# A change to a kernel

A Trainium2 kernel in Tile. Each change is traced through the code before it is run; then its result is given, and at the end why.

## The inputs

From the reference program:

~~~python
D_MODEL = 1024
BATCH = 1
SEQ = 256
DEPTH = 2
N_EVEN = (DEPTH + 1) // 2
N_ODD = DEPTH // 2
D_A = D_MODEL // 2
D_B = D_MODEL // 2
CONV_A = 31
CONV_B = 3
D_IN_EVEN = 2 * D_A + 3 * D_B
D_RNN = D_MODEL
RNN_BLOCK = 256
RNN_HEADS = D_RNN // RNN_BLOCK
CONV_C = 4
LRU_C = 8.0
N_EXPERTS = 16
N_EXPERT_GROUPS = 4
EXPERTS_PER_GROUP = N_EXPERTS // N_EXPERT_GROUPS
TOP_K = 2
D_EXPERT = D_MODEL
MOE_BLOCK = 128
LN_EPS = 1e-5
ALPHA = (2.0 * DEPTH) ** 0.25
BETA = (8.0 * DEPTH) ** -0.25
HEAD_DIM = 64
A_HEADS = 4
IDX_HEADS = 8
IDX_DIM = 64
DSA_TOPK_MAX = 256
DSA_IDX_SCALE = (IDX_HEADS ** -0.5) * (IDX_DIM ** -0.5)
B_HEADS = 4
MOBA_BLOCK = 256
MOBA_TOPK = 3
MOBA_Q_CHUNK = 64
C_HEADS = 8
Q_BLOCK = 128
D_FF = 2816
ROPE_THETA = 10000.0
RMS_EPS = 1e-6
A_WIDTH = A_HEADS * HEAD_DIM
B_WIDTH = B_HEADS * HEAD_DIM
C_WIDTH = C_HEADS * HEAD_DIM
MIX_WIDTH = A_WIDTH + B_WIDTH + C_WIDTH
IN_WIDTH = sum(IN_SIZES)
_drawn_inputs = setup_inputs
def setup_inputs(seed=0):
    out = dict(first_inputs(seed))
    for name, value in second_inputs(seed + 1).items():
        if name != "x":
            out[name + "_2"] = value
    return out
def setup_inputs(seed=0):
    import zlib
    import numpy as np
    out = dict(_drawn_inputs(seed))
    spreads = {}
    factors = {'even_a_ln_g': 2.682,
     'even_a_ln_b': 2.754,
     'odd_b_gate_a': 7.209,
     'odd_b_gate_x': 6.414,
     'a_q_norm_2': 6.952,
     'a_k_norm_2': 7.623,
     'b_q_norm_2': 7.714,
     'b_k_norm_2': 7.604,
     'c_q_norm_2': 6.119,
     'c_k_norm_2': 6.311}
    for name, (base, spread) in spreads.items():
        noise = np.random.default_rng([zlib.crc32(name.encode()), seed]).standard_normal(out[name].shape)
        drawn = base * np.exp(spread * noise) if base else spread * noise
        out[name] = __import__('jax').numpy.asarray(drawn.astype(out[name].dtype))
    for name, factor in factors.items():
        out[name] = (out[name] * factor).astype(out[name].dtype)
    return out
~~~

## The kernel

This version passes the check below. Parts that the changes do not touch are left out, as marked.

~~~python
from contextlib import ExitStack
import numpy as np
import concourse.bass as bass
import concourse.tile as tile
from concourse import mybir
F32 = mybir.dt.float32
F32R = mybir.dt.float32r
BF = mybir.dt.bfloat16
I32 = mybir.dt.int32
AF = mybir.ActivationFunctionType
OP = mybir.AluOpType
AX = mybir.AxisListType
PSUM = bass.MemoryType.PSUM
D = 1024
S = 256
KC = 8
D_FF = 2816
class Stream:
    def __init__(self, k):
        self.k, self.items, self.pools, self.free = k, [], {}, {}
        self.loaded, self.used, self.tiles, self.held, self.n = 0, 0, {}, [], 0
# ... lines 22 to 24 left out
    def add(self, items, where, extra=(), name=None):
# ... lines 26 to 31 left out
    def fill(self):
        while self.loaded < len(self.items):
            key, shape, parts, where = self.items[self.loaded]
# ... lines 35 to 57 left out
def cols(ap, c0, n, h=None):
# ... lines 59 to 77 left out
def rows(ap, r0, n):
    return ap[r0:r0 + n, :].rearrange("(c p) e -> p c e", p=128)
def split(k, w):
    nc = k.nc
    a, b = w.shape[1], w.shape[2]
    h, l = [k.split.tile([128, 1024], F32R, name=n)[:, :a * b].rearrange("p (a b) -> p a b", a=a) for n in ("wh", "wl")]
    with k.tc.high_priority(offset=k.prio):
        nc.scalar.activation(h, w, AF.Copy)
        nc.vector.tensor_tensor(l, w, h.bitcast(F32), OP.subtract)
# ... lines 87 to 92 left out
def transpose_half(k, src, xh, xl, tt, g):
    nc = k.nc
    p = k.ps.tile([128, 4, 128], F32, name="pB", bufs=4)
    for i in range(4):
        nc.tensor.transpose(p[:, i, :], src[:, i * 128:(i + 1) * 128], k.ident)
    h = xh[:, g * 4:g * 4 + 4, tt * 128:(tt + 1) * 128]
    l = xl[:, g * 4:g * 4 + 4, tt * 128:(tt + 1) * 128]
    nc.scalar.activation(h, p, AF.Copy)
    nc.vector.tensor_tensor(l, p, h.bitcast(F32), OP.subtract)
def rms_xT(k, x, gb):
    with k.tc.high_priority(offset=BPRIO):
        return rms_xT_(k, x, gb)
def rms_xT_(k, x, gb):
    nc = k.nc
    xh = k.act.tile([128, KC, S], F32R, name="xh")
    xl = k.act.tile([128, KC, S], F32R, name="xl")
    for tt in range(2):
        sq = [k.two.tile([128, 512], F32, name="sq", bufs=2) for _ in range(2)]
        ss = k.two.tile([128, 4], F32, name="ss", bufs=2)
# ... lines 112 to 115 left out
        nc.vector.tensor_scalar(ss[:, 2:3], ss[:, 2:3], 1.0 / D, 1e-6, OP.mult, OP.add)
        nc.gpsimd.tensor_tensor(ss[:, 3:4], ss[:, 2:3], k.mhalf, OP.pow)
        for g in range(2):
            e = slice(g * 512, (g + 1) * 512)
            nc.vector.scalar_tensor_tensor(sq[g], x[:, tt, e], ss[:, 3:4], gb[:, e], OP.mult, OP.mult)
# ... lines 121 to 133 left out
def stationary(k, key, xh, xl, nf, tag="pB"):
    P = [k.ps.tile([128, 2, S], F32, name=tag, bufs=4) for _ in range((nf + 1) // 2)]
    st = min(4, 1024 // (nf * 128))
    for half in range(2):
        v = k.ws.get(key + (half,))
        for c0 in range(0, 4, st):
            h, l = split(k, v[:, c0:c0 + st, :])
            for i in range(st):
                c = half * 4 + c0 + i
                for f in range(nf):
                    mm3(k, P[f // 2][:, f % 2, :], h[:, i, f * 128:(f + 1) * 128],
                        l[:, i, f * 128:(f + 1) * 128], xh[:, c, :], xl[:, c, :],
                        c == 0 and f % 2 == 0, c == KC - 1, skip_group_check=True)
        k.ws.done()
    return P
def ffn(k, tag, x, gb):
    with k.tc.tile_pool(name="ffn" + tag, bufs=2) as pool:
        return ffn_(k, tag, x, gb, pool)
def ffn_(k, tag, x, gb, pool):
    nc = k.nc
    k.prio = PRIOS["f"]
    xh, xl = rms_xT(k, x, gb)
    ng = 6
    nf = lambda g: 4 if g < 5 else 2
    Y = [[k.ps.tile([128, 512], F32, name="pA", bufs=4) for _ in range(2)] for _ in range(2)]
    H = {}
    def mm(g, f, tt, n, w, last=False):
# ... lines 161 to 174 left out
    def down_last():
        T = []
        for g in (ng - 2, ng - 1):
            for i in range(nf(g) // 2):
                v = k.ws.get((tag, "d", g, i))
                T += [(g, 2 * i + f, split(k, v[:, f:f + 1, :])) for f in range(2)]
        for tt in range(2):
            for n in range(2):
                for j, (g, f, w) in enumerate(T):
                    mm(g, f, tt, n, w, j == len(T) - 1)
# ... lines 185 to 187 left out
        for _ in range(len(T) // 2):
            k.ws.done()
    for g in range(ng):
        G = stationary(k, (tag, "g", g), xh, xl, nf(g))
# ... lines 192 to 196 left out
        for i in range(nf(g) // 2):
# ... lines 198 to 200 left out
            nc.scalar.activation(hh[:, 2 * i:2 * i + 2], s, AF.Copy)
            nc.vector.tensor_tensor(hl[:, 2 * i:2 * i + 2], s, hh[:, 2 * i:2 * i + 2].bitcast(F32),
                                    OP.subtract)
        H[g] = (hh, hl)
    down_last()
# ... lines 206 to 219 stand in the diff
    k.nc.sync.dma_start(b, k.rows_d[r:r + 1, :n].to_broadcast([128, n]))
    return b
H_W = [
    ("iq", [(384, 512)]),
# ... lines 224 to 238 left out
def moving(k, key, xh, xl, n):
    P = [k.ps.tile([128, 512], F32, name="pA", bufs=4) for _ in range(2)]
    for half in range(2):
        v = k.ws.get(key + (half,))
        for c0 in range(0, 4, 2):
            h, l = split(k, v[:, c0:c0 + 2, :])
            for i in range(2):
                c = half * 4 + c0 + i
                for tt in range(2):
                    t = slice(tt * 128, (tt + 1) * 128)
                    mm3(k, P[tt][:, :n], xh[:, c, t], xl[:, c, t], h[:, i, :], l[:, i, :], c == 0, c == KC - 1)
# ... lines 250 to 274 left out
def rope(k, pool, src, H, C, Sn, out, tmpn="rp"):
    nc = k.nc
    b = pool.tile([128, 8, 64], F32, name=tmpn, bufs=1)[:, :H]
    bc = lambda t: t[:, None, :].to_broadcast([128, H, t.shape[1]])
# ... lines 279 to 282 left out
def head_rstd(k, pool, src, H, rs, scl=None):
# ... lines 284 to 288 left out
    nc.gpsimd.tensor_tensor(rs, rs, k.mhalf[:, 0:1].to_broadcast([128, H]), OP.pow)
def heads_T(k, src, dst, tt):
    nc = k.nc
    H = src.shape[1]
    p = k.ps.tile([128, 4, 128], F32, name="pB", bufs=4)
    for j in range(H // 2):
        nc.tensor.transpose(p[:, j, :], src[:, 2 * j:2 * j + 2, :], k.ident)
    nc.scalar.activation(dst[:, :, tt * 128:(tt + 1) * 128], p[:, :H // 2], AF.Copy)
def qk(k, qT, kT, j0, qt, shared, nb=None):
    nc = k.nc
    n = (qt + 1) * 128
    P = [k.ps.tile([128, 2, S], F32, name="pB", bufs=4) for _ in range(2)]
    for j in range(2):
        for s in range(2):
            r = slice(64 * s, 64 * s + 64)
            o = P[s][:, j, :n]
            nc.tensor.matmul(o, qT[r, j0 + j, qt * 128:(qt + 1) * 128],
                             kT[r, 0 if shared else j0 + j, :n], start=j == 0, stop=nb is None,
                             skip_group_check=True)
    if nb is not None:
        for j in range(2):
            for s in range(2):
                h = 2 * (j0 + j) + s
                nc.tensor.matmul(P[s][:, j, :n], k.ident[:8, h:h + 1].to_broadcast([8, 128]), nb[:, :n],
                                 start=False, stop=True, skip_group_check=True)
    return P
def softmax_pv(k, pool, P, qt, masks, scl, V, O, j0, shared):
# ... lines 316 to 332 left out
    for kt in range(qt + 1):
        pp = k.ps.tile([128, 4, 128], F32, name="pB", bufs=4)
        for h in range(4):
            nc.tensor.transpose(pp[:, h, :], sm[:, h, kt * 128:(kt + 1) * 128], k.ident)
        nc.scalar.activation(pt[:, kt], pp, AF.Copy)
    for j in range(2):
        for kt in range(qt + 1):
            for s in range(2):
                h = 2 * j + s
                v = V[:, kt, 0 if shared else 2 * (j0 + j) + s, :]
                nc.tensor.matmul(O[j0 + j][64 * s:64 * s + 64, qt * 128:(qt + 1) * 128], v, pt[:, kt, h, :],
                                 start=kt == 0, stop=kt == qt, skip_group_check=True)
def hybrid(k, tag, x, gb, prm, cs):
    nc, tc = k.nc, k.tc
    with tc.tile_pool(name="hyb" + tag, bufs=1) as pool:
        def new(shape, name, dt=F32, bufs=1):
            return pool.tile(shape, dt, name=name, bufs=bufs)
# ... lines 350 to 363 left out
        for tt in range(2):
# ... lines 365 to 375 left out
        for tt in range(2):
# ... lines 377 to 398 left out
        pc = k.ps.tile([128, 512], F32, name="pB", bufs=4)
        nc.tensor.matmul(pc[:8, :S], lf[:, 0], k.upto, start=True, stop=False, skip_group_check=True)
        nc.tensor.matmul(pc[:8, 128:S], lf[:, 1], k.upto[:, :128], start=False, stop=True, skip_group_check=True)
        nck = new([8, S], "nck")
        nc.scalar.activation(nck, pc[:8, :S], AF.Copy, scale=-1.0)
        amask = new([128, 2, S], "amask")
        for qt in range(2):
# ... lines 406 to 429 left out
            nc.vector.tensor_scalar(am, wk[:, :n], -3.2e38, NEG, OP.is_gt, OP.mult)
            nc.vector.tensor_tensor(amask[:, qt, d], amask[:, qt, d], k.causal, OP.min)
        OH = new([128, 8, S], "oh", F32R)
        OL = new([128, 8, S], "ol", F32R)
        def out_split(c, o):
            nc.scalar.activation(OH[:, c], o, AF.Copy)
            nc.vector.tensor_tensor(OL[:, c], o, OH[:, c].bitcast(F32), OP.subtract)
        def attend(c0, qT, kT, j0, mask, scl, V, shared, nb=None, gate=None):
            po = k.ps.tile([128, 2, S], F32, name="pB", bufs=4)
# ... lines 439 to 452 left out
        T = {}
        for nm, gi in (("cq", 4), ("ck", 5)):
            P = moving(k, (tag, nm), xh, xl, 512)
            T[nm] = new([128, 4, S], "T4", bufs=2)
            for tt in range(2):
# ... lines 458 to 463 left out
                nc.vector.tensor_tensor(r, src, rs[:, :, None].to_broadcast([128, 8, 64]), OP.mult)
                nc.gpsimd.tensor_tensor(r, r, prm[:, None, gi * 64:gi * 64 + 64].to_broadcast([128, 8, 64]),
                                        OP.mult)
                heads_T(k, r, T[nm], tt)
        P = moving(k, (tag, "cv"), xh, xl, 512)
        cv = new([128, 2, 8, 64], "cv")
        for tt in range(2):
            nc.scalar.activation(cv[:, tt], hd(P[tt], 0, 8), AF.Copy)
        G = stationary(k, (tag, "cg"), xh, xl, 4, "pA")
# ... lines 473 to 476 left out
        for j0 in (0, 2):
            attend(4 + j0, T["cq"], T["ck"], j0, cm, None, cv, False, nck, [sg[:, j0], sg[:, j0 + 1]])
# ... lines 479 to 482 left out
        for tt in range(2):
# ... lines 484 to 489 left out
            nc.vector.tensor_tensor(r[:, 4:], r[:, 4:], rsb[:, tt, 4:, None].to_broadcast([128, 4, 64]), OP.mult)
# ... lines 491 to 494 left out
        for tt in range(2):
            nc.scalar.activation(bv[:, tt], hd(P[tt], 0, 4), AF.Copy)
# ... lines 497 to 500 left out
        out_proj(k, (tag, "o"), OUT_CH, OH, OL, 4, end)
    return x
ALPHA = 4.0 ** 0.25
NE = 16
CAP = 64
def layer_norm(k, z, gb, bb):
    with k.tc.high_priority(offset=BPRIO):
        return layer_norm_(k, z, gb, bb)
def layer_norm_(k, z, gb, bb):
    nc = k.nc
    for tt in range(2):
# ... lines 512 to 518 left out
        for g in range(2):
            y = z[:, tt, g * 512:(g + 1) * 512]
            e = slice(g * 512, (g + 1) * 512)
            nc.vector.scalar_tensor_tensor(y, y, mv[:, 0:1], gb[:, e], OP.subtract, OP.mult)
            nc.vector.scalar_tensor_tensor(y, y, mv[:, 3:4], bb[:, e], OP.mult, OP.add)
    return z
def moe_items(tag, w1, w3, w2):
    out = []
    for e in range(NE):
# ... lines 528 to 557 stand in the diff
                 (("lg", NE), ("pr", NE), ("sc", 8), ("sums", 24), ("gs", 11), ("gw", 11), ("gn", 4), ("g8", 8),
                  ("pm", NE + 6), ("wk", NE + 6), ("m8", 8), ("r8", 8), ("st", 12), ("mv", 6), ("c", NE))}
            for n, c0 in (("gs", 4), ("g8", 1), ("pm", NE), ("r8", 2)):
                v.memset(t[n][:, c0:], -5.0)
            self.T.append(t)
        self.M, self.G, self.POS = (k.one.tile([128, 2, NE], F32, name=n) for n in ("M", "G", "POS"))
        self.one = small(1, "one")
    def half(self, tt, n, rows):
# ... lines 566 to 568 left out
        t = self.T[tt]
        e = slice(n * 512, (n + 1) * 512)
        v.bn_stats(t["st"][:, n * 6:n * 6 + 6], z[:, tt, e])
        p = k.ps.tile([128, 4, 128], F32, name="pB", bufs=4)
        for i in range(4):
            nc.tensor.transpose(p[:, i, :], z[:, tt, (n * 4 + i) * 128:(n * 4 + i + 1) * 128], k.ident)
        nc.scalar.activation(self.xT[tt][:, n * 4:n * 4 + 4], p, AF.Copy)
        if n == 0 and tt == 0:
            self.pp = k.ps.tile([128, 5, NE], F32, name="pB", bufs=4)
        pl = self.pp[:, 3 + tt]
        for c in range(n * 4, n * 4 + 4):
            last = nc.tensor.matmul(pl, self.xT[tt][:, c], self.W[:, c], start=c == 0, stop=c == KC - 1,
                                    skip_group_check=True)
# ... lines 582 to 589 left out
        with k.tc.high_priority(offset=CPRIO):
# ... lines 591 to 593 left out
        zh, zl = self.zh, self.zl = [k.act.tile([128, 2, D], F32R, name=n) for n in ("xh", "xl")]
        for i in range(2):
            for g in range(2):
                e = slice(g * 512, (g + 1) * 512)
                y = z[:, i, e]
                m = self.T[i]["mv"]
                v.tensor_scalar(y, y, m[:, 0:1], m[:, 3:4], OP.subtract, OP.mult)
                with k.tc.issue_after(self.T[0]["exp"].ins), k.tc.issue_after(pow_.ins):
                    nc.scalar.activation(zh[:, i, e], y, AF.Copy)
                    nc.gpsimd.tensor_tensor(zl[:, i, e], y, zh[:, i, e].bitcast(F32), OP.subtract)
        with k.tc.high_priority(offset=CPRIO):
# ... lines 605 to 610 left out
        gb, bb = rows
        with k.tc.issue_after(last.ins):
            for i in range(2):
                for g in range(2):
                    e = slice(g * 512, (g + 1) * 512)
                    y = z[:, i, e]
                    v.scalar_tensor_tensor(y, y, ALPHA, gb[:, e], OP.mult, OP.mult)
                    v.scalar_tensor_tensor(y, bb[:, e], ALPHA, y, OP.mult, OP.add)
# ... lines 619 to 627 stand in the diff
        v = nc.vector
        t = self.T[tt]
        lg, pr, sc, sums, gs, gw, gn, g8, pm, wk, m8, r8, _, mv, c = list(t.values())[:15]
        q = lambda a: a.rearrange("p (g e) -> p g e", e=4)
# ... lines 632 to 646 left out
        v.tensor_scalar(gn, gw[:, 0:4], -9.0, -1.0, OP.is_equal, OP.add)
        v.tensor_tensor(q(pm[:, :NE]), gn[:, :, None].to_broadcast([128, 4, 4]), q(pr), OP.add)
        v.max(m8, pm[:, :NE])
        v.tensor_copy(r8[:, 0:2], m8[:, 0:2])
        v.match_replace(wk, r8, pm, -9.0)
        v.tensor_scalar(self.M[:, tt], wk[:, :NE], -9.0, None, OP.is_equal)
        v.tensor_tensor(sc[:, 6:7], m8[:, 0:1], m8[:, 1:2], OP.add)
        v.reciprocal(sc[:, 6:7], sc[:, 6:7])
        v.scalar_tensor_tensor(self.G[:, tt], pm[:, :NE], sc[:, 6:7], self.M[:, tt], OP.mult, OP.mult)
    def slots(self, tt):
        k = self.k
        nc = k.nc
# ... lines 659 to 666 stand in the diff
    for tt in range(2):
        nc.tensor.matmul(pp[:, 2], ones, M[:, tt], start=tt == 0, stop=tt == 1, skip_group_check=True)
    F = pool.tile([128, 3, NE], F32, name="F")
    cnt = pool.tile([128, NE], F32, name="cnt")
    nc.vector.tensor_copy(cnt, pp[:, 2])
    for i in range(3):
        nc.vector.tensor_scalar(F[:, i], cnt, float(CAP * (i + 1)), None, OP.is_gt)
    O = pool.tile([128, 3 * NE], F32, name="O")
    Ff = F.rearrange("p a b -> p (a b)")
    nc.vector.tensor_tensor_scan(O, k.upto[:, 128:128 + 3 * NE], Ff, 0.0, OP.mult, OP.add)
    nx = pool.tile([1, 1], I32, name="nx")
    nc.vector.tensor_copy(nx, O[0:1, 3 * NE - 1:])
    return Ff, O, nx
def gather(k, route, oh, n, out):
    xth, xtl = route.zh, route.zl
    gain, bias = (k.cp[c][:, route.l] for c in ("ln1_g", "ln1_b"))
    nc = k.nc
    per = 512 // n
    P = [k.ps.tile([128, per, n], F32, name="pA", bufs=4) for _ in range(KC // per)]
    for tt in range(2):
        for c in range(KC):
            o = P[c // per][:, c % per]
            f = slice(c * 128, (c + 1) * 128)
            nc.tensor.matmul(o, xth[:, tt, f], oh[tt], start=c % per == 0 and tt == 0, stop=False,
                             skip_group_check=True)
            nc.tensor.matmul(o, xtl[:, tt, f], oh[tt], start=False, stop=tt == 1, skip_group_check=True)
    for c in range(KC):
        nc.scalar.activation(out[:, c], P[c // per][:, c % per], AF.Identity, scale=gain[:, c:c + 1],
                             bias=bias[:, c:c + 1])
def expert(k, pool, xg, pos, gate, acc, get, done):
    nc = k.nc
    pst = k.ps.tile([128, S], F32, name="pB", bufs=4)
    for tt in range(2):
        nc.tensor.transpose(pst[:, tt * 128:(tt + 1) * 128], pos[tt].to_broadcast([128, 128]), k.ident)
    st = pool.tile([128, S], F32, name="st", bufs=1)
    nc.vector.tensor_scalar(st, pst, k.slot, None, OP.is_equal)
    Hs = {}
    for nm in "13":
        h = Hs[nm] = k.ps.tile([128, 512], F32, name="pB", bufs=4)
        for i in range(4):
            v = get(nm, i)
            for q in range(2):
                c = 2 * i + q
                for j in range(2):
                    nc.tensor.matmul(h[64 * j:64 * j + 64], xg[:, c], v[:, q, j * 512:(j + 1) * 512],
                                     start=c == 0, stop=c == KC - 1, skip_group_check=True)
            done()
    hb = pool.tile([128, 512], F32, name="hb", bufs=1)
    nc.scalar.activation(hb, Hs["1"], AF.Silu)
    nc.vector.tensor_tensor(hb, hb, Hs["3"], OP.mult)
    pt = k.ps.tile([128, 4, 128], F32, name="pB", bufs=4)
    for i in range(4):
        nc.tensor.transpose(pt[:, i], hb[:, i * 128:(i + 1) * 128], k.ident)
    hT = pool.tile([128, 4, 2, 64], F32, name="hT", bufs=1)
    nc.scalar.activation(hT.rearrange("p a b c -> p a (b c)"), pt, AF.Copy)
    y = k.ps.tile([128, 512], F32, name="pB", bufs=4)
    for i in range(4):
        v = get("2", i)
        for q in range(2):
            f = 2 * i + q
            for j in range(2):
# ... lines 728 to 734 stand in the diff
        for j in range(2):
            r = slice(64 * j, 64 * j + 64)
            nc.tensor.matmul(po[j], st[r, tt * 128:(tt + 1) * 128], ys[r], start=True, stop=True)
        for j in range(2):
            e = slice(j * 512, (j + 1) * 512)
            nc.vector.scalar_tensor_tensor(acc[:, tt, e], po[j], gate[tt], acc[:, tt, e], OP.mult, OP.add)
def moe(k, tag, x, route, rows, w1, w3, w2, ov_at=5):
    nc, tc = k.nc, k.tc
    with ExitStack() as ctx, ExitStack() as ctx_c:
        pool = ctx.enter_context(tc.tile_pool(name="moe" + tag, bufs=1, reuse_waits="tile"))
        ring_c = ctx_c.enter_context(tc.tile_pool(name="ringC" + tag, bufs=NC, side="right", reuse_waits="tile"))
        k.ws.pool("C", ring_c, NC)
        xgp = [pool]
        M, G, POS, pp = route.M, route.G, route.POS, route.pp
        acc = x
        def pick(e):
# ... lines 751 to 758 stand in the diff
        F, O, nx = overflow_blocks(k, pool, M, pp)
        def overflow(pool):
            n = nc.values_load(nx[0:1, 0:1], min_val=0, max_val=7)
            ctr = pool.tile([128, 1], F32, name="ctr")
            nc.vector.memset(ctr, 1.0)
            with tc.If(n > 0):
                with tc.For_i(0, n):
                    t = lambda nm, sh: pool.tile(sh, F32, name="v" + nm, bufs=1)
                    sel, b48, e16 = t("sel", [128, 48]), t("b48", [128, 48]), t("e16", [128, NE])
                    sc = t("sc", [128, 8])
                    nc.vector.scalar_tensor_tensor(sel, O, ctr, F, OP.is_equal, OP.mult)
# ... lines 770 to 778 left out
                    p16 = t("p16", [128, 2, NE])
                    oh = pool.tile([128, 2, CAP], F32R, name="voh")
                    for tt in range(2):
                        nc.vector.tensor_tensor(p16[:, tt], POS[:, tt], e16, OP.mult)
                        nc.vector.tensor_reduce(sc[:, 2 + tt:3 + tt], p16[:, tt], AX.X, OP.add)
                        nc.vector.tensor_tensor(sc[:, 2 + tt:3 + tt], sc[:, 2 + tt:3 + tt], sc[:, 1:2], OP.subtract)
                        nc.vector.tensor_tensor(p16[:, tt], G[:, tt], e16, OP.mult)
                        nc.vector.tensor_reduce(sc[:, 4 + tt:5 + tt], p16[:, tt], AX.X, OP.add)
                        nc.vector.tensor_tensor(oh[:, tt], k.iota64, sc[:, 2 + tt:3 + tt].to_broadcast([128, CAP]),
                                                OP.is_equal)
                    xg = pool.tile([128, KC, CAP], F32, name="vxg")
                    gather(k, route, [oh[:, 0], oh[:, 1]], CAP, xg)
                    er = nc.sync.value_load(ei[0:1, 0:1], min_val=0, max_val=NE - 1)
                    def get(nm, i):
                        src = {"1": w1, "3": w3, "2": w2}[nm]
                        v = pool.tile([128, 2, D], F32, name="vw", bufs=1)
# ... lines 795 to 797 left out
                    expert(k, pool, xg, [sc[:, 2:3], sc[:, 3:4]], [sc[:, 4:5], sc[:, 5:6]], acc, get,
                           lambda: None)
        for e in range(NE):
            if e == 2:
                k.ws.free["C"] = 0
# ... lines 803 to 816 stand in the diff
def even_items(tag, w_in, w_out):
    out = []
    for nm, c in (("av", 0), ("ag", 512), ("bc", 1536), ("bx", 2048), ("bb", 1024)):
        out += col_items((tag, nm), w_in, [(c, 512)])
# ... lines 821 to 830 left out
def x_T(k, x):
    xh = k.act.tile([128, KC, S], F32R, name="xh")
    xl = k.act.tile([128, KC, S], F32R, name="xl")
    with k.tc.high_priority(offset=BPRIO):
        for tt in range(2):
# ... lines 836 to 838 left out
def out_proj(k, key, order, hh, hl, tail, end):
    Y = [[k.ps.tile([128, 512], F32, name="pA", bufs=4) for _ in range(2)] for _ in range(2)]
# ... lines 841 to 852 left out
    T = []
    for i in range(8 - tail, 8, 2):
        v = k.ws.get(key + (i // 2,))
        T += [(i + q, split(k, v[:, q:q + 1, :])) for q in range(2)]
    for tt in range(2):
        for n in range(2):
            for i, w in T:
# ... lines 860 to 864 left out
def mix_out(k, key, order, hh, hl, x, l, pool, rows, xT):
    r = Route(k, pool, x, l, xT)
    def end(tt, n, y):
        e = slice(n * 512, (n + 1) * 512)
        k.nc.vector.scalar_tensor_tensor(x[:, tt, e], x[:, tt, e], ALPHA, y, OP.mult, OP.add)
        r.half(tt, n, rows)
    k.nc.scalar.activation(r.one, hh[:, order[-1], 0:1].bitcast(F32), AF.Exp, scale=0.0)
    out_proj(k, key, order, hh, hl, TAIL, end)
    return r
def even_mixer(k, tag, x, xt, rows, cp, pool):
    nc, tc = k.nc, k.tc
    with tc.tile_pool(name="split" + tag, bufs=SB) as k.split:
        k.prio = PRIOS["e"]
        xh = k.act.tile([128, KC, S], F32R, name="xh")
        xl = k.act.tile([128, KC, S], F32R, name="xl")
        with tc.high_priority(offset=BPRIO):
            for c in range(0, KC, 2):
                h = xh[:, c:c + 2]
                nc.scalar.activation(h, xt[:, c:c + 2], AF.Copy)
                nc.vector.tensor_tensor(xl[:, c:c + 2], xt[:, c:c + 2], h.bitcast(F32), OP.subtract)
# ... lines 885 to 889 left out
        for j in range(NDG):
            nc.gpsimd.tensor_scalar(dg[:, j], k.ident, cp["a_dw"][:, 2, j:j + 1], None, OP.mult)
# ... lines 892 to 901 left out
        for j in range(31):
            for c in range(2):
                if c and j >= ND1:
                    continue
                w = cp["a_dw"][:, c, j:j + 1]
                if j == 0:
                    nc.vector.tensor_scalar(a[:, c], ap[:, c, j:j + S], w, cp["a_b"][:, c:c + 1], OP.mult, OP.add)
                else:
                    nc.vector.scalar_tensor_tensor(a[:, c], ap[:, c, j:j + S], w, a[:, c], OP.mult, OP.add)
        def tap(c, j):
            t = pool.tile([128, S], F32, name="tap", bufs=3)
            nc.scalar.activation(t, ap[:, c, j:j + S], AF.Copy, scale=cp["a_dw"][:, c, j:j + 1])
            nc.gpsimd.tensor_tensor(a[:, c], a[:, c], t, OP.add)
# ... lines 915 to 921 stand in the diff
        nc.scalar.activation(a[:, 2], pc, AF.Identity, bias=cp["a_b"][:, 2:3])
        for j in range(NDG, 31):
            tap(2, j)
        for j in range(ND1, 31):
            tap(1, j)
        C = stationary(k, (tag, "bc"), xh, xl, 4, "pA")
        for i in range(2):
            nc.scalar.activation(bc[:, 2 * i:2 * i + 2], C[i], AF.Copy)
# ... lines 930 to 932 left out
        for c in range(4):
            for j in range(3):
                w = cp["b_dw"][:, c, j:j + 1]
# ... lines 936 to 939 left out
        B = stationary(k, (tag, "bb"), xh, xl, 4, "pA")
        rows = [load_row(k, pool.tile([128, D], F32, name=n), r) for n, r in zip(("ap", "bp"), rows)]
        hh = k.act.tile([128, KC, S], F32R, name="xh")
        hl = k.act.tile([128, KC, S], F32R, name="xl")
        for i in range(2):
            s = slice(2 * i, 2 * i + 2)
            o = slice(4 + 2 * i, 6 + 2 * i)
            nc.vector.tensor_tensor(bc[:, s], B[i], bc[:, s], OP.mult)
            nc.scalar.activation(hh[:, o], bc[:, s], AF.Copy)
            nc.vector.tensor_tensor(hl[:, o], bc[:, s], hh[:, o].bitcast(F32), OP.subtract)
        pm = k.ps.tile([128, S], F32, name="pB", bufs=4)
        for c in range(4):
            nc.tensor.matmul(pm, mean512, a[:, c], start=c == 0, stop=c == 3)
        for c in range(4):
            nc.vector.tensor_tensor(a[:, c], a[:, c], pm, OP.subtract)
        pv = k.ps.tile([128, 8], F32, name="pB", bufs=4)
# ... lines 956 to 961 left out
        for tt in range(2):
            for c in range(4):
                nc.tensor.matmul(pv[:, tt:tt + 1], sq[c][:, tt * 128:(tt + 1) * 128], mean512[:, 0:1],
                                 start=c == 0, stop=c == 3, skip_group_check=True)
        rs = pool.tile([128, 2], F32, name="rs")
        nc.vector.tensor_scalar(rs, pv[:, 0:2], 1e-5, None, OP.add)
        nc.gpsimd.tensor_tensor(rs, rs, k.mhalf.to_broadcast([128, 2]), OP.pow)
        pr = k.ps.tile([128, S], F32, name="pB", bufs=4)
        for tt in range(2):
            nc.tensor.transpose(pr[:, tt * 128:(tt + 1) * 128], rs[:, tt:tt + 1].to_broadcast([128, 128]), k.ident)
        for c in range(4):
            nc.vector.tensor_tensor(a[:, c], a[:, c], pr, OP.mult)
            nc.scalar.activation(a[:, c], a[:, c], AF.Silu, scale=cp["a_g"][:, c:c + 1], bias=cp["a_lb"][:, c:c + 1])
            nc.scalar.activation(hh[:, c], a[:, c], AF.Copy)
            nc.vector.tensor_tensor(hl[:, c], a[:, c], hh[:, c].bitcast(F32), OP.subtract)
        xT = pool.tile([128, 2, KC, 128], F32, name="a")
        return mix_out(k, (tag, "o"), [4, 5, 6, 7, 0, 1, 2, 3], hh, hl, x, 0, pool, rows, [xT[:, 0], xT[:, 1]])
def odd_mixer(k, tag, x, rows, cp):
    nc, tc = k.nc, k.tc
    with tc.tile_pool(name="odd" + tag, bufs=1) as pool, tc.tile_pool(name="split" + tag, bufs=SB) as k.split:
        k.prio = PRIOS["o"]
        xh, xl = x_T(k, x)
        xr = pool.tile([128, KC, S], F32, name="xr")
        gate = {nm: pool.tile([128, KC, S], F32, name=nm) for nm in ("ga", "gx")}
        xp = pool.tile([128, KC, 3 + S], F32, name="xp")
        nc.gpsimd.memset(xp[:, :, :3], 0.0)
        sp = pool.tile([128, 8], F32, name="sp")
        l1 = log1p_exp_neg_abs(k, pool, cp["lam"], 8)
        nc.vector.tensor_scalar(sp, cp["lam"], -1.0, 0.0, OP.mult, OP.max)
# ... lines 991 to 994 left out
        for t in (2, 3):
            U = stationary(k, (tag, t), xh, xl, 4)
            for c in range((t - 2) * 4, (t - 2) * 4 + 4):
                u = U[c % 4 // 2][:, c % 2]
                nc.scalar.activation(xp[:, c, 3:], u, AF.Copy)
                nc.scalar.activation(xr[:, c], u, AF.Identity, scale=cp["c_dw"][:, c, 3:4], bias=cp["c_b"][:, c:c + 1])
                for j in (2, 1, 0):
                    nc.vector.scalar_tensor_tensor(xr[:, c], xp[:, c, j:j + S], cp["c_dw"][:, c, j:j + 1], xr[:, c],
                                                   OP.mult, OP.add)
        for nm, b in (("ga", cp["g_a"]), ("gx", cp["g_x"])):
            g = gate[nm]
            v = k.ws.get((tag, nm))
            for h in range(4):
                p = k.ps.tile([128, 2, S], F32, name="pB", bufs=4)
                for j in range(2):
                    for i in range(2):
                        nc.tensor.matmul(p[:, j], v[:, 2 * h + i, j * 128:(j + 1) * 128], xr[:, 2 * h + i],
                                         start=i == 0 and j == 0, stop=i == 1, skip_group_check=True)
# ... lines 1013 to 1017 left out
        th = pool.tile([128, KC, 3 + S], F32, name="xp")[:, :, :S]
        with k.tc.high_priority(offset=OPRIO):
            for c in range(0, KC, 2):
# ... lines 1021 to 1027 left out
            for c in range(0, KC, 2):
# ... lines 1029 to 1033 left out
        hh = pool.tile([128, KC, S], F32R, name="ga")
        hl = pool.tile([128, KC, S], F32R, name="gx")
        for t in (0, 1):
            U = stationary(k, (tag, t), xh, xl, 4)
            for i in range(2):
# ... lines 1039 to 1042 left out
                nc.scalar.activation(hh[:, s], g, AF.Copy)
                nc.vector.tensor_tensor(hl[:, s], g, hh[:, s].bitcast(F32), OP.subtract)
        gb = pool.tile([128, 2, D], F32, name="xp")
        rows = [load_row(k, gb[:, i], r) for i, r in enumerate(rows)]
        xT = pool.tile([128, 2, KC, 128], F32, name="xr")
        return mix_out(k, (tag, "o"), list(range(8)), hh, hl, x, 1, pool, rows, [xT[:, 0], xT[:, 1]])
def warm(k, n):
    p = k.ps.tile([128, 128], F32, name="pB", bufs=4)
    ones = k.upto[:, 128:]
    for i in range(n):
        k.nc.tensor.matmul(p, ones, ones, start=True, stop=True)
def consts(k, pool):
    nc = k.nc
    jp = pool.tile([128, 128], I32, name="ap")
    nc.gpsimd.iota(jp, pattern=[[1, 128]], base=0, channel_multiplier=-1)
    def new(name, n, pool=k.const):
        t = pool.tile([128, n], F32, name=name)
        setattr(k, name, t)
        return t
    def ramp(t, pattern, base, cm=0):
        nc.gpsimd.iota(t, pattern=pattern, base=base, channel_multiplier=cm, allow_small_or_imprecise_dtypes=True)
    nc.vector.memset(new("upto", 256)[:, 128:], 1.0)
# ... lines 1065 to 1071 stand in the diff
    for j in range(2):
        ramp(k.slot[64 * j:64 * j + 64], [[0, 1]], 1, 1)
    ramp(new("ecode", 48, k.one).rearrange("p (a b) -> p a b", b=NE), [[0, 3], [1, NE]], 0)
    ramp(new("bcode", 48, k.one).rearrange("p (a b) -> p a b", b=NE), [[CAP, 3], [0, NE]], CAP)
def masks(k):
    v = k.nc.vector
    jp = k.two.tile([128, 128], I32, name="jp")
    k.nc.gpsimd.iota(jp, pattern=[[1, 128]], base=0, channel_multiplier=-1)
    k.causal01, k.causal2, k.later = (k.two.tile([128, n], F32, name=nm)
                                      for nm, n in (("causal01", 128), ("causal2", 256), ("later", 128)))
    v.tensor_scalar(k.causal01, jp, 0.0, None, OP.is_le)
    v.memset(k.causal2[:, :128], 0.0)
    k.causal = k.causal2[:, 128:]
    v.tensor_scalar(k.causal, jp, 0.0, NEG, OP.is_gt, OP.mult)
    v.tensor_scalar(k.later, jp, 0.0, -3e38, OP.is_gt, OP.mult)
# ... lines 1087 to 1096 stand in the diff
XL = ["gpsimd", "gpsimd", "vector", "vector"]
NDG = 16
SB = 3
NWARM = 10
NWARM2 = 9
ND1 = 25
# ... lines 1103 to 1108 stand in the diff
    nc = k.nc = tc.nc
    k.tc = tc
    with ExitStack() as ctx:
        def pool(name, bufs=1, **kw):
            return ctx.enter_context(tc.tile_pool(name=name, bufs=bufs, **kw))
        k.const = pool("const")
        k.act = pool("act")
# ... lines 1116 to 1122 stand in the diff
        for name, sh in COLS:
            n = int(np.prod(sh))
# ... lines 1125 to 1131 stand in the diff
        ws.add(first, one)
        ws.add(moe_items("m0", d["moe_w1"][0], d["moe_w3"][0], d["moe_w2"][0]), one, EXTRA, "C")
        ws.add(odd_items("o", d["odd_w_in"][0], d["odd_w_gate_a"][0], d["odd_w_gate_x"][0], d["odd_w_out"][0]), one)
        ws.add(moe_items("m1", d["moe_w1"][1], d["moe_w3"][1], d["moe_w2"][1]), one, EXTRA, "C")
        for l in range(2):
            ws.add(ffn_items(f"f{l}", d["ffn1_w_gate_2"][l], d["ffn1_w_up_2"][l], d["ffn1_w_down_2"][l]), "A")
            ws.add(hyb_items(f"h{l}", d["w_in_2"][l], d["w_out_2"][l]), "A")
            ws.add(ffn_items(f"g{l}", d["ffn2_w_gate_2"][l], d["ffn2_w_up_2"][l], d["ffn2_w_down_2"][l]), "A")
        with tc.tile_pool(name="one", bufs=1) as k.one, tc.tile_pool(name="ringB", bufs=NB) as ringB:
            ws.pools["B"], ws.free["B"] = ringB, NB
# ... lines 1142 to 1147 stand in the diff
                for c in range(4):
                    if c % 2 == 0:
# ... lines 1150 to 1156 stand in the diff
            with tc.high_priority():
                consts(k, ep)
            for l in range(2):
                ln1 = R_LN1 + l, R_LN1 + 2 + l
                if l == 0:
                    with even:
                        r = even_mixer(k, "e", x, xt, ln1, cp, ep)
                else:
                    r = odd_mixer(k, "o", x, ln1, cp)
                x = moe(k, f"m{l}", x, r, (R_LN2 + l, R_LN2 + 2 + l), d["moe_w1"][l], d["moe_w3"][l], d["moe_w2"][l])
        k.two = pool("two")
        k.split = pool("split2", SB2)
        def gain(r, get=load_row):
# ... lines 1170 to 1175 stand in the diff
            x = ffn(k, f"f{l}", x, gs.pop(0))
            gs.append(gain(R_F2 + l))
            x = hybrid(k, f"h{l}", x, gs.pop(0), prm, cs)
            if l == 0:
                gs.append(gain(R_F1 + 1))
            x = ffn(k, f"g{l}", x, gs.pop(0))
        ov = out.rearrange("o (t p) d -> p (o t) d", p=128)
        for tt in range(2):
            nc.scalar.dma_start(ov[:, tt], x[:, tt])
_BIG = ["x", "xt", "even_w_in", "even_w_out", "odd_w_in", "odd_w_gate_a", "odd_w_gate_x", "odd_w_out",
        "moe_w1", "moe_w3", "moe_w2", "ffn1_w_gate_2", "ffn1_w_up_2", "ffn1_w_down_2", "w_in_2", "w_out_2",
        "ffn2_w_gate_2", "ffn2_w_up_2", "ffn2_w_down_2"]
# ... lines 1188 to 1195 stand in the diff
    tap = lambda w: w.T.reshape(-1, 128, w.shape[0]).transpose(1, 0, 2).reshape(128, -1)
    inv = (np.float32(1) / np.float32(10000) ** (np.arange(0, 64, 2, dtype=np.float32) / np.float32(64)))
    ang = np.arange(S, dtype=np.float32)[:, None] * inv.astype(np.float32)[None]
    c, s = np.cos(ang), np.sin(ang)
    cs = np.stack([np.concatenate([c, c], 1), np.concatenate([-s, s], 1)], 1)
    cs = cs.reshape(2, 128, 2, 64).transpose(1, 0, 2, 3).reshape(128, -1)
    cols_ = np.concatenate([
        tap(i["even_a_dw"][0]), col(i["even_a_dw_b"][0]), col(i["even_a_ln_g"][0]), col(i["even_a_ln_b"][0]),
        tap(i["even_b_dw"][0]), tap(i["odd_c_dw"][0]), col(i["odd_c_dw_b"][0]), col(i["odd_b_gate_a"][0]),
# ... lines 1205 to 1220 stand in the diff
    nc = _bacc.Bacc("TRN2", target_bir_lowering=False, num_devices=1)
    ins = {f"in_{n}": a for n, a in arrays(inputs).items()}
    d = {n[3:]: nc.dram_tensor(n, a.shape, mybir.dt.from_np(a.dtype), kind="ExternalInput").ap()
         for n, a in ins.items()}
    out = nc.dram_tensor("out_0", (1, S, D), F32, kind="ExternalOutput").ap()
# ... lines 1226 to 1229 left out
~~~

## The check

Each version is built for the chip and then run in the instruction-level simulator with its race detector on. The run must end, and the outputs must be finite and agree with the reference within bounds. A version can fail by a data race, a semaphore race, a deadlock, NaN or inf, wrong values, a read of memory that it has not written, or a refusal by the build. The simulator fills memory that was never written with NaN and refuses most reads of bytes that still belong to an earlier tile. Tile gives a tile its slot at its first write; tiles of one tag take their slots in the order in which the code first writes them, while other ready work may be reordered; a deadlock over slots is found when the kernel is built.

## Change 1, to the kernel above

~~~diff
--- before.py
+++ after.py
@@ -206,14 +206,13 @@
     return x
 def bcast_row(k, b, r):
     nc = k.nc
-    n = b.shape[1]
     nr = k.rows.shape[0]
-    for i in range((n + 511) // 512):
-        m = min(512, n - 512 * i)
-        p = k.ps.tile([128, 512], F32, name="pB", bufs=4)
-        nc.tensor.matmul(p[:, :m], k.ident[:nr, 2 * r + i:2 * r + i + 1].to_broadcast([nr, 128]), k.rows[:, :m],
-                         start=True, stop=True)
-        nc.scalar.activation(b[:, 512 * i:512 * i + m], p[:, :m], AF.Copy)
+    for h in range(2):
+        p = k.ps.tile([128, 4, 128], F32, name="pB", bufs=4)
+        for i in range(4):
+            j = 8 * r + 4 * h + i
+            nc.tensor.matmul(p[:, i], k.ident[:nr, j:j + 1].to_broadcast([nr, 128]), k.rows, start=True, stop=True)
+        nc.scalar.activation(b[:, 512 * h:512 * h + 512], p, AF.Copy)
     return b
 def load_row(k, b, r):
     n = b.shape[1]
@@ -528,30 +527,31 @@
         for nm, w in (("1", w1), ("3", w3), ("2", w2)):
             out += row_items((tag, e, nm), w[e], list(range(8)))
     return out
-def route_consts(k):
+def route_consts(k, pool):
     nc = k.nc
     v = nc.vector
-    W = k.route_w = k.one.tile([128, KC, 2, 2, NE], F32, name="route_w")
+    W = k.route_w = k.one.tile([128, KC, 2, NE], F32, name="route_w")
+    B = pool.tile([128, KC, 2, NE], F32, name="route_b")
     k.route_c = k.one.tile([128, 2, NE], F32, name="route_c")
-    for i, n in enumerate(("ln1_g", "ln1_b")):
+    wr = k.wr.rearrange("p (c e) -> p c e", e=NE)
+    p = k.ps.tile([128, 2, 2, NE], F32, name="pB", bufs=4)
+    for i, (n, T) in enumerate((("ln1_g", W), ("ln1_b", B))):
         for l in range(2):
-            v.tensor_tensor(W[:, :, i, l], k.cp["wr"], k.cp[n][:, l, :, None].to_broadcast([128, KC, NE]), OP.mult)
-    br = k.cp["br"]
-    p = k.ps.tile([128, 2, 2, NE], F32, name="pB", bufs=4)
-    for c in range(KC):
-        nc.tensor.matmul(p, k.upto[:, 128:], W[:, c], start=c == 0, stop=c == KC - 1)
-    mean = k.one.tile([128, 2, NE], F32, name="route_m")
+            v.tensor_tensor(T[:, :, l], wr, k.cp[n][:, l, :, None].to_broadcast([128, KC, NE]), OP.mult)
+        for c in range(KC):
+            nc.tensor.matmul(p[:, i], k.upto[:, 128:], T[:, c], start=c == 0, stop=c == KC - 1)
+    mean = pool.tile([128, 2, NE], F32, name="route_m")
     v.tensor_scalar(mean, p[:, 0], 1.0 / D, None, OP.mult)
     for l in range(2):
-        v.tensor_tensor(W[:, :, 0, l], W[:, :, 0, l], mean[:, None, l].to_broadcast([128, KC, NE]), OP.subtract)
-        v.tensor_tensor(k.route_c[:, l], p[:, 1, l], br, OP.add)
+        v.tensor_tensor(W[:, :, l], W[:, :, l], mean[:, None, l].to_broadcast([128, KC, NE]), OP.subtract)
+        v.tensor_tensor(k.route_c[:, l], p[:, 1, l], k.cp["br"], OP.add)
 class Route:
     def __init__(self, k, pool, z, l, xT):
         nc = k.nc
         v = nc.vector
         self.k, self.z, self.l, self.xT = k, z, l, xT
         small = lambda w, n: pool.tile([128, w], F32, name=n)
-        self.W, self.c = k.route_w[:, :, 0, l], k.route_c[:, l]
+        self.W, self.c = k.route_w[:, :, l], k.route_c[:, l]
         self.T = []
         for tt in range(2):
             t = {n: small(w, f"{n}{tt}") for n, w in
@@ -619,9 +619,9 @@
     def pick(self, tt, e):
         k = self.k
         if tt == 0:
-            self.OH = k.one.tile([128, 2, 4, CAP], F32R, name="OH")
-        return k.nc.vector.tensor_tensor(self.OH[:, tt], k.iota64[:, None, :].to_broadcast([128, 4, CAP]),
-                                         self.POS[:, tt, e:e + 4, None].to_broadcast([128, 4, CAP]), OP.is_equal)
+            self.OH = k.one.tile([128, 2, PK, CAP], F32R, name="OH")
+        return k.nc.vector.tensor_tensor(self.OH[:, tt], k.iota64[:, None, :].to_broadcast([128, PK, CAP]),
+                                         self.POS[:, tt, e:e + PK, None].to_broadcast([128, PK, CAP]), OP.is_equal)
     def choose(self, tt, pl):
         k = self.k
         nc = k.nc
@@ -659,8 +659,8 @@
         pp = self.pp
         if tt:
             nc.tensor.matmul(pp[:, 1], k.upto[:, 128:], self.M[:, 0], start=True, stop=False, skip_group_check=True)
-        nc.tensor.matmul(pp[:, tt], k.before, self.M[:, tt], start=not tt, stop=True, skip_group_check=True)
-        nc.vector.scalar_tensor_tensor(self.POS[:, tt], pp[:, tt], 1.0, self.M[:, tt], OP.add, OP.mult)
+        nc.tensor.matmul(pp[:, tt], k.upto[:, :128], self.M[:, tt], start=not tt, stop=True, skip_group_check=True)
+        nc.vector.tensor_tensor(self.POS[:, tt], pp[:, tt], self.M[:, tt], OP.mult)
 def overflow_blocks(k, pool, M, pp):
     nc = k.nc
     ones = k.upto[:, 128:]
@@ -728,7 +728,7 @@
                 nc.tensor.matmul(y[64 * j:64 * j + 64], hT[:, f % 4, f // 4], v[:, q, j * 512:(j + 1) * 512],
                                  start=f == 0, stop=f == KC - 1, skip_group_check=True)
         done()
-    ys = pool.tile([128, 512], F32, name="ys", bufs=1)
+    ys = pool.tile([128, 512], F32, name="hb", bufs=1)
     nc.scalar.activation(ys, y, AF.Copy)
     for tt in range(2):
         po = [k.ps.tile([128, 512], F32, name="pA", bufs=4) for _ in range(2)]
@@ -751,8 +751,8 @@
             if e:
                 for tt in range(2):
                     route.pick(tt, e)
-            xg = xgp[e // 4 % 2].tile([128, KC, 4 * CAP], F32, name="xg")
-            gather(k, route, [route.OH[:, tt].rearrange("p a b -> p (a b)") for tt in range(2)], 4 * CAP, xg)
+            xg = xgp[e // PK % 2].tile([128, KC, PK * CAP], F32, name="xg")
+            gather(k, route, [route.OH[:, tt].rearrange("p a b -> p (a b)") for tt in range(2)], PK * CAP, xg)
             return xg
         with k.tc.high_priority(offset=BPRIO):
             xg = pick(0)
@@ -803,14 +803,14 @@
                 ctx_c.close()
                 vp = ctx.enter_context(tc.tile_pool(name="over" + tag, bufs=1, reuse_waits="tile"))
                 xgp.append(vp)
-            if e and e % 4 == 0:
+            if e and e % PK == 0:
                 xg = pick(e)
             if e == ov_at:
                 overflow(vp)
             if e == NE - 3:
-                gb = pool.tile([128, KC, 4 * CAP], F32, name="xg").rearrange("p a b -> p (a b)")
-                rows = [bcast_row(k, gb[:, i * D:(i + 1) * D], r) for i, r in enumerate(rows)]
-            expert(k, pool, xg[:, :, (e % 4) * CAP:(e % 4 + 1) * CAP],
+                gb = vp.tile([128, 2, D], F32, name="vw")
+                rows = [bcast_row(k, gb[:, i], r) for i, r in enumerate(rows)]
+            expert(k, pool, xg[:, :, (e % PK) * CAP:(e % PK + 1) * CAP],
                    [POS[:, tt, e:e + 1] for tt in range(2)], [G[:, tt, e:e + 1] for tt in range(2)], acc,
                    lambda nm, i, e=e: k.ws.get((tag, e, nm, i)), k.ws.done)
         return layer_norm(k, acc, *rows)
@@ -915,7 +915,7 @@
         nc.scalar.activation(a[:, 3], ap[:, 3, 0:S], AF.Identity, scale=cp["a_dw"][:, 3, 0:1], bias=cp["a_b"][:, 3:4])
         for j in range(1, 31):
             tap(3, j)
-        route_consts(k)
+        route_consts(k, pool)
         pc = k.ps.tile([128, S], F32, name="pB", bufs=4)
         for j in range(NDG):
             nc.tensor.matmul(pc, dg[:, j], ap[:, 2, j:j + S], start=j == 0, stop=j == NDG - 1)
@@ -1065,7 +1065,6 @@
     nc.vector.tensor_scalar(new("ident", 128), jp, 0.0, None, OP.is_equal)
     nc.vector.memset(new("mhalf", 1), -0.5)
     warm(k, NWARM)
-    nc.vector.tensor_scalar(new("before", 128, k.one), jp, 0.0, None, OP.is_gt)
     nc.vector.tensor_scalar(k.upto[:, :128], jp, 0.0, None, OP.is_ge)
     ramp(new("iota64", CAP, k.one), [[1, CAP]], 1)
     new("slot", 1, k.one)
@@ -1087,10 +1086,11 @@
 COLS = [("a_dw", (4, 31)), ("a_b", (4,)), ("a_g", (4,)), ("a_lb", (4,)), ("b_dw", (4, 3)),
         ("c_dw", (8, 4)), ("c_b", (8,)), ("g_a", (8,)), ("g_x", (8,)), ("lam", (8,)),
         ("ln1_g", (2, 8)), ("ln1_b", (2, 8)), ("br", (NE,)),
-        ("wr", (8, NE)), ("cs", (4, 64))]
+        ]
 NCOLS = sum(int(np.prod(s)) for _, s in COLS)
-R_LN1, R_LN2, R_F1, R_MIX, R_F2, R_PRM, NROWS = 0, 4, 8, 10, 12, 14, 16
-NA, NB, NC = 7, 7, 5
+R_LN2, R_F1, R_LN1, R_MIX, R_F2, R_PRM, NROWS = 0, 4, 6, 10, 12, 14, 16
+NPE = 5
+NA, NB, NC = 7, 7, 6
 EXTRA = range(NA + NB, NA + NB + NC)
 PRIOS = dict(e=400, o=400, f=60, h=60)
 TAIL = 6
@@ -1103,6 +1103,7 @@
 SB2 = 3
 OPRIO = 0
 BPRIO = 1000
+PK = 2
 CPRIO = 2000
 def build(tc, d, out):
     k = K()
@@ -1116,7 +1117,7 @@
         k.ps = pool("ps", 4, space=PSUM)
         ringA = pool("ringA", NA)
         x = k.act.tile([128, 2, D], F32, name="x")
-        k.rows = k.const.tile([2 * NROWS, D // 2], F32, name="rows")
+        k.rows = k.const.tile([8 * NPE, D // 8], F32, name="rows")
         k.rows_d = d["rows"]
         ct = k.const.tile([128, NCOLS], F32, name="ct")
         cp, o = {}, 0
@@ -1125,7 +1126,6 @@
             cp[name] = ct[:, o:o + n] if len(sh) == 1 else ct[:, o:o + n].rearrange("p (a b) -> p a b", a=sh[0])
             o += n
         k.cp = cp
-        cs = ct[:, NCOLS - 256:].rearrange("p (t c d) -> p t c d", t=2, c=2)
         ws = k.ws = Stream(k)
         one = ["A", "B"]
         first = even_items("e", d["even_w_in"][0], d["even_w_out"][0])
@@ -1142,6 +1142,7 @@
             even = ExitStack()
             ep = even.enter_context(tc.tile_pool(name="even", bufs=1))
             xt = ep.tile([128, KC, S], F32, name="a")
+            k.wr = ep.tile([128, KC * NE], F32, name="wr")
             for i in range(2):
                 key, shape, [(dst, src)], where = ws.items[i]
                 p = []
@@ -1150,7 +1151,8 @@
                         p.append((xt[:, 4 * i + c:4 * i + c + 2], rows(d["xt"], 512 * i + c * 128, 256)))
                     p.append(((slice(c, c + 1),) + dst[1:], src[:, c:c + 1]))
                 if i:
-                    p += [(ct, d["cols"]), (k.rows, d["rows"].rearrange("r (h n) -> (r h) n", h=2))]
+                    p += [(ct, d["cols"]), (k.rows, d["rows"][:NPE].rearrange("r (h n) -> (r h) n", h=8)),
+                          (k.wr, d["wr"])]
                 ws.items[i] = (key, shape, p, where)
             ws.pool("A", ringA, NA)
             nc.sync.dma_start(x, d["x"].rearrange("o (t p) d -> p (o t) d", p=128))
@@ -1170,6 +1172,8 @@
             return get(k, k.two.tile([128, D], F32, name="gain", bufs=2), r)
         gs = [gain(R_F1, bcast_row)]
         masks(k)
+        cs = k.two.tile([128, 2, 2, 64], F32, name="cs")
+        nc.sync.dma_start(cs.rearrange("p t c d -> p (t c d)"), d["cs"])
         for l in range(2):
             gs.append(gain(R_MIX + l))
             prm = load_row(k, k.two.tile([128, 392], F32, name="prm", bufs=1), R_PRM + l)
@@ -1188,8 +1192,7 @@
 def arrays(i):
     a = {n: np.ascontiguousarray(i[n]) for n in _BIG if n != "xt"}
     a["xt"] = np.ascontiguousarray(np.asarray(i["x"])[0].T)
-    a["cols"], a["rows"] = layout(i)
-    return a
+    return a | layout(i)
 def layout(i):
     i = {n: np.asarray(v, dtype=np.asarray(v).dtype) for n, v in i.items() if n not in _BIG}
     col = lambda v: np.ascontiguousarray(v).reshape(-1, 128).T
@@ -1205,16 +1208,17 @@
         col(i["odd_b_gate_x"][0]), col(i["odd_lam"][0]),
         *[col(i[n][l]) for n in ("ln1_g", "ln1_b") for l in range(2)],
         np.broadcast_to(i["b_router"], (128, NE)),
-        i["w_router"].reshape(8, 128, NE).transpose(1, 0, 2).reshape(128, -1), cs.astype(np.float32)], 1)
+        ], 1)
+    wr = i["w_router"].reshape(8, 128, NE).transpose(1, 0, 2).reshape(128, -1)
     rows_ = np.zeros((NROWS, D), np.float32)
-    rows_[0:2], rows_[2:4] = i["ln1_g"], i["ln1_b"]
-    rows_[4:6], rows_[6:8] = i["ln2_g"], i["ln2_b"]
-    rows_[8:10], rows_[10:12], rows_[12:14] = i["ffn1_norm_2"], i["mix_norm_2"], i["ffn2_norm_2"]
+    for r, n in ((R_LN2, "ln2_g"), (R_LN2 + 2, "ln2_b"), (R_F1, "ffn1_norm_2"), (R_LN1, "ln1_g"),
+                 (R_LN1 + 2, "ln1_b"), (R_MIX, "mix_norm_2"), (R_F2, "ffn2_norm_2")):
+        rows_[r:r + 2] = i[n]
     for l in range(2):
         for j, n in enumerate(("a_q", "a_k", "b_q", "b_k", "c_q", "c_k")):
-            rows_[14 + l, 64 * j:64 * j + 64] = i[n + "_norm_2"][l]
-        rows_[14 + l, 384:392] = i["forget_bias_2"][l]
-    return np.ascontiguousarray(cols_), rows_
+            rows_[R_PRM + l, 64 * j:64 * j + 64] = i[n + "_norm_2"][l]
+        rows_[R_PRM + l, 384:392] = i["forget_bias_2"][l]
+    return {"cols": np.ascontiguousarray(cols_), "rows": rows_, "wr": np.ascontiguousarray(wr), "cs": cs.astype(np.float32)}
 def kernel(**inputs):
     import concourse.bacc as _bacc
     from concourse.bass_utils import run_bass_kernel_spmd as _run
~~~

### Trace

1. The hunks in order.
- `bcast_row`: two "pB" tiles of [128, 4, 128], four matmuls each, column `j` of `k.ident`.
- `route_consts`: takes `pool`; separate `W` and `B`, `mean` in that pool, `wr` from `k.wr`; `Route.W` is indexed with one axis fewer.
- `pick`: PK experts per one-hot, PK = 2.
- `slots`: `k.before` and the +1 replaced by `k.upto[:, :128]`.
- `expert`: `ys` takes tag "hb".
- `moe`: `xg` sized by PK, the cadence is PK, and `gb` moves to `vp`, tag "vw".
- `consts`: "before" removed.
- Constants: "wr" and "cs" leave COLS, row numbers permuted, NPE = 5, NC 5 to 6.
- `build`: `k.rows` is [40, 128], new tiles `k.wr` and `cs`.
- `arrays`/`layout`: dict of four arrays.

2. Row table. `d["rows"][:NPE].rearrange("r (h n) -> (r h) n", h=8)` turns 5 x 1024 into 40 x 128, so partition 8r+q holds columns 128q to 128q+127 of row r. In `bcast_row`, `j = 8 * r + 4 * h + i`. For r=0, h=0, i=0, j is 0; for r=2, h=1, i=1, j is 21, columns 640 to 767; for r=4, h=1, i=3, j is 39, the last partition. Destination `512 * h` plus 128i agrees. Are any broadcast rows beyond 4? Callers give R_LN2+l = 0,1, R_LN2+2+l = 2,3 and `gain(R_F1, bcast_row)` = 4. Row 5 goes through default `load_row`, which reads `k.rows_d`, the full 16-row DRAM array. No index leaves the table.

3. The matmuls in that function. Each has `start=True, stop=True` into another 128 columns of one bank. The Trainium skill says the first-matmul flag clears the bank's written bits but not its data. No slice is accumulated a second time, so data of slices 0 to 2 survives the start of slice 3. The contraction has 40 partitions starting at 0, all loaded; the tile is 2 KiB, one bank.

4. The copy `nc.scalar.activation(b[:, 512 * h:512 * h + 512], p, AF.Copy)` has a 512-wide output and a [4, 128] input. Is this refused? Both are 512 contiguous elements per partition, in the same order, so the values are right. Elsewhere `hT.rearrange("p a b c -> p a (b c)")` matches the shape exactly, which hints that shapes might be compared, but no printed line compares them. An operand is a start address with step and count pairs, so the engine has no trouble with it. This stays a small builder risk.

5. Row contents. `rows_[r:r+2]` fills 0 ln2_g, 2 ln2_b, 4 ffn1, 6 ln1_g, 8 ln1_b, 10 mix, 12 ffn2, 14 and 15 prm. `ln1 = R_LN1 + l, R_LN1 + 2 + l` is 6,8 and 7,9, loaded from DRAM. All agree.

6. Columns. COLS now ends at `br`, and the concatenation ends at `b_router`; NCOLS follows. `cs` was the last 256 columns; now `cs.astype(np.float32)` is [128, 256] and lands in a [128, 2, 2, 64] tile through "p t c d -> p (t c d)", the same layout. Its DMA precedes `hybrid` in code, and Tile tracks that write before the reads.

7. `k.wr`. Who writes it? The pair `(k.wr, d["wr"])` joins item 1's parts beside `(ct, d["cols"])`, a pair of the same form. `fill` is left out. Its reader, `route_consts(k, pool)`, runs in `even_mixer` with the "even" pool still open. The [128, 128] view "p (c e)" gives c as chunk, matching `reshape(8, 128, NE).transpose(1, 0, 2)`.

8. `route_consts`. `p[:, i]` is [128, 2, 16], and `T[:, c]` is [128, 2, 16]. For i=0 eight matmuls sum ones times W; then i=1, c=0 starts and clears the bank's bits, after group 0 has ended; its data stay. W changes (subtract mean) only after the matmuls read it and after p[:, 0] is read. `self.W` = `k.route_w[:, :, l]` is [128, 8, 16], so `self.W[:, c]` is still [128, 16]. W and `route_c` live in `k.one`, which spans both layers; B and mean are not used later. This hunk holds.

9. `slots`. `jp` is column minus partition. `upto[:, :128]` is jp >= 0, so column m sums partitions p <= m. Old value: strictly earlier count plus 1, times M. New value: inclusive count times M; where M = 1 they are equal, where M = 0 both are 0. For tt=1 the ones-matmul with M[:, 0] opens the group and the inclusive one adds with start False. The vector op reads one PSUM and one SBUF tensor, which is legal. Other users of `k.before` could only sit in left-out lines.

10. `pick` and `gather` at PK = 2: n = 128, per = 4, two pA tiles of [128, 4, 128], one bank each. tt=0, c=0 starts bank 0 and clears its bits; c=1 without start finds clear bits and overwrites, then its xtl matmul adds; c=4 starts bank 1; c=7 ends it. tt=1 has no start and adds in all. Only one clear occurs per bank, before any other slice there. Correct sums.

11. `moe` cadence. e=0: `xgp[0]`. e=2: the `if e == 2` block closes ring C, makes `vp` and appends it, before `if e and e % PK == 0` calls `pick(2)`, which takes `xgp[1]`; the list has two members by then. e=4 returns to pool, whose xg was last read by expert 1. e=14 gives index 7 % 2 = 1, vp, last read by expert 11. POS slice 14:16 is in range. Expert e reads `(e % 2) * 64`, in range. OH in `k.one` has one slot: each new pick waits for the preceding gather's matmuls, which precede it in code. zh and zl in `k.act` are next claimed only by the following mixer, so the later last gather at e=14 still finds them.

12. Ring C. An expert is twelve items (3 weights times `get` for 4 values of i). EXTRA is now 14 to 19; experts 0 and 1 consume 0 to 23 before e=2, so item 19 is done before `ctx_c.close()`. Six slots, six items; no wait is stranded.

13. `ys` in tag "hb". Order of first writes: hb, then ys, then the next expert's hb. hb's last reader is the transposes into pt, earlier than y's matmuls; ys's last reader is the po matmuls. Each wait points backwards, so there is no cycle. The same holds in the overflow loop.

14. `gb` in "vw", [128, 2, 1024], the same size as `get`'s tile. The overflow block is at e=5, `gb` at e=13, so loop uses are earlier. `layer_norm(k, acc, *rows)` is traced inside the ExitStack, with vp alive. Pool xg is no longer reused for it, so pick(14) does not collide.

15. Space. Ring C grows by 8 KiB; opposite it xg gives 4, OH 1, ys 2, rows 1.5, columns 1.5, route_w 1 and before 0.5 KiB. In the even phase wr, B and mean add about 1.6 KiB against larger persistent savings; cs adds 1 KiB late against 3 KiB from const. The total cannot be formed, but no phase grows.

16. Weighing. No fault was found. The riskiest new access is `pick(2)` into `vp`, closed by `xgp.append(vp)` standing earlier in the same trip; the copy of step 4 is the remaining builder doubt. The forecast is a pass.

Verdict before the run: it passes the check (chance of passing: 84 in 100).

### Result

The version passed the check.

## Why change 1 passed

A near version deadlocked:

~~~text
DeadlockException: Deadlock detected!
Tile xg_3349 (needed by I-3355, InstActivation from kernel.py::215) is waiting for a slot of tag 'xg' (without tag= or offset=, a tile's tag is its name) of pool 'moem0' (bufs=1); all of that tag's slots are held by xg_3202.
Tile pB_3374 (needed by I-3375, InstMatmult from kernel.py::700) is waiting for a slot of tag 'pB' (without tag= or offset=, a tile's tag is its name) of pool 'ps' (bufs=4); all of that tag's slots are held by pB_3350, pB_3356, pB_3362, pB_3368.
[cut]
~~~

From that version to this one:

~~~diff
--- before.py
+++ after.py
@@ -809,6 +809,6 @@
                 overflow(vp)
             if e == NE - 3:
-                gb = pool.tile([128, KC, 4 * CAP], F32, name="xg").rearrange("p a b -> p (a b)")
-                rows = [bcast_row(k, gb[:, i * D:(i + 1) * D], r) for i, r in enumerate(rows)]
+                gb = vp.tile([128, 2, D], F32, name="vw")
+                rows = [bcast_row(k, gb[:, i], r) for i, r in enumerate(rows)]
             expert(k, pool, xg[:, :, (e % PK) * CAP:(e % PK + 1) * CAP],
                    [POS[:, tt, e:e + 1] for tt in range(2)], [G[:, tt, e:e + 1] for tt in range(2)], acc,
~~~

The place that could break is the first write of `gb` at e = 13, ahead of `expert` 13 in the code. With PK = 2, `xgp[e // PK % 2]` at e = 12 gives 6 % 2 = 0, so the tile for experts 12 and 13 sits in `pool` under tag "xg", one slot. The near version asked for `gb` under that same tag and pool.

The message shows the cycle: `xg_3349` waits for the slot held by `xg_3202`. The four "pB" slots are held by `pB_3350`, `pB_3356`, `pB_3362` and `pB_3368`, likely the four `bcast_row` tiles (two rows, two halves) whose copies into `gb` cannot start. `pB_3374`, likely expert 13's first "pB" tile, then waits, so expert 13 never reads `xg_3202` and frees it.

`gb = vp.tile([128, 2, D], F32, name="vw")` prevents this: the other "vw" tiles belong to the overflow loop at e = 5. In the kernel before the change, 12 // 4 % 2 = 1 placed the live tile in `vp`, so `pool`'s slot was last needed by expert 11.

The rule, from the statement of the check and the message: a slot must not be requested before its holder's last reader when that reader needs what the requester holds.

On a chip. No chip run of this version is shown, and a pass in the simulator leaves that open.

The trace in hindsight. The forecast was right. Step 14's check of the "vw" order decided it. Its further reason is false: "Pool xg is no longer reused for it, so pick(14) does not collide". `pick(14)` uses `xgp[1]`, which is `vp`; the collision avoided was with the tile of `pick(12)` in `pool`, still to be read by expert 13. Step 16 accordingly named `pick(2)` as the riskiest access.

Step 11: "next claimed only by the following mixer" is false for layer 1, where `rms_xT_` in `ffn` claims "xh" and "xl" next.

Step 7 rested on left-out lines of `fill`, and step 9 on left-out lines for other users of `k.before`. The pass settles the shape doubt of step 4, the space total of step 15 and these two for the build and simulator.

To carry over. When the number of experts per gather changes and tiles alternate between two one-slot pools, recompute which pool holds the live tile at each other place that borrows that tag, and check whether its last reader comes after the borrowing write in the code.
